# A change to a kernel

A Trainium2 kernel in raw Bass. Each change is traced through the code before it is run; then its result is given, and at the end why.

## The inputs

From the reference program:

~~~python
D_MODEL = 2048
BATCH = 1
SEQ = 256
DEPTH = 1
GLA_HEADS = 4
GLA_KEY_DIM = D_MODEL // 2
GLA_VALUE_DIM = D_MODEL
GLA_HEAD_K = GLA_KEY_DIM // GLA_HEADS
GLA_HEAD_V = GLA_VALUE_DIM // GLA_HEADS
GK_RANK = 16
GATE_LOGIT_NORMALIZER = 16.0
CHUNK = 64
CONV_WIDTH = D_MODEL
CONV_K = 3
FFN_HIDDEN = ((8 * D_MODEL + 3 * 256 - 1) // (3 * 256)) * 256
EPS = 1e-6
IN_SPLITS = [
    GLA_KEY_DIM,
    GLA_KEY_DIM,
    GLA_VALUE_DIM,
    GLA_VALUE_DIM,
    GK_RANK,
    CONV_WIDTH,
    CONV_WIDTH,
    CONV_WIDTH,
    D_MODEL,
    D_MODEL,
]
IN_COLS = int(sum(IN_SPLITS))
SPLIT_IDX = [int(i) for i in np.cumsum(IN_SPLITS)[:-1]]
HYENA_WIDTH = 1024
CONV_WIDTH_2 = 3
FILTER_EMB_DIM = 33
FILTER_HIDDEN = 64
DECAY_TARGET = 1e-2
FAST_DECAY_PCT = 0.3
SLOW_DECAY_PCT = 1.5
DECAY_SHIFT = 0.05
N_HEADS = 8
QK_NOPE_DIM = 128
QK_ROPE_DIM = 64
V_HEAD_DIM = 128
Q_LORA_RANK = 512
KV_LORA_RANK = 256
ROPE_THETA = 10000.0
Q_BLOCK = 128
ATTN_WIDTH = N_HEADS * V_HEAD_DIM
def setup_inputs(seed=0):
    out = dict(first_inputs(seed))
    for name, value in second_inputs(seed + 1).items():
        if name != "x":
            out[name + "_2"] = value
    return out
def setup_inputs(seed=0):
    import zlib
    import numpy as np
    out = dict(_drawn_inputs(seed))
    spreads = {}
    factors = {'b_gk_up': 2.764,
     'gla_norm_w': 5.776,
     'ffn_norm_w': 2.753,
     'hyena_conv_b_2': 2.846,
     'filt_b1_2': 3.19,
     'filt_b2_2': 2.746,
     'ffn_conv_b_2': 4.978}
    for name, (base, spread) in spreads.items():
        noise = np.random.default_rng([zlib.crc32(name.encode()), seed]).standard_normal(out[name].shape)
        drawn = base * np.exp(spread * noise) if base else spread * noise
        out[name] = __import__('jax').numpy.asarray(drawn.astype(out[name].dtype))
    for name, factor in factors.items():
        out[name] = (out[name] * factor).astype(out[name].dtype)
    return out
~~~

## The kernel

This version passes the check below. Parts that the changes do not touch are left out, as marked.

~~~python
from contextlib import ExitStack, contextmanager
import numpy as np
import concourse.bass as bass
from concourse import mybir
F32 = mybir.dt.float32
F32R = mybir.dt.float32r
ALU = mybir.AluOpType
ACT = mybir.ActivationFunctionType
AX = mybir.AxisListType
P = 128
D = 2048
S = 256
DT = D // P
# ... lines 14 to 17 left out
GT = FT // GROUPS
KD = GT // 2
RAW = 4
SPLIT = 2
HEADS = 4
# ... lines 23 to 42 left out
U_WO = 129
U_FF1 = 145
FF_UNITS = 2 * GT + 2 * DT
T_FF1 = 145
FF_TILES = 2 * GT + DT
class Steps:
    def __init__(self, engine, sem):
        self.engine, self.sem, self.n, self.run = engine, sem, 0, 0
# ... lines 51 to 78 left out
HY = 1024
HT = HY // P
LQ, LKV = 512, 256
QT, KVT = LQ // P, LKV // P
NH = 8
ROPE = 64
QK_SCALE = (P + ROPE) ** -0.5
# ... lines 86 to 88 left out
N_HY = 4
# ... lines 90 to 93 left out
U_WO2 = U_HY2 + 3 * HT - N_HY
# ... lines 95 to 102 left out
T_WO2 = T_HY2 + 3 * HT - N_HY
T_FF2 = T_WO2 + DT
V_LAT = 3 * DT + FT
V_MIX = V_LAT + DT
V_PRE = V_MIX + DT
# ... lines 108 to 110 left out
def build_program(nc, d, out):
    ctx = ExitStack()
    with ctx:
# ... lines 114 to 119 left out
        w_hi = at("w_hi", 32 * KB, [P, SPLIT, 2048], F32R)
        w_lo = at("w_lo", 48 * KB, [P, SPLIT, 2048], F32R)
        h = at("h", 64 * KB, [P, DT, S])
        xa = at("xa", 80 * KB, [P, DT, 2 * S], F32R)
        misc = 112 * KB
        small = at("small", misc, [P, 2, S])
        tmp = at("tmp", misc + 2 * KB, [P, 4, S])
# ... lines 127 to 146 left out
        xb = at("xb", A + 32 * KB, [P, DT, 2 * S], F32R)
# ... lines 148 to 158 left out
        xh = at("xh", A, [P, 3 * HT, S])
        q_n = at("q_n", A + 24 * KB, [P, NH, S])
# ... lines 161 to 169 left out
        rstd1 = at("rstd1", A + 73 * KB + 512, [P, S])
# ... lines 171 to 196 left out
        mix_f = at("mix_f", A + 53 * KB, [P, DT, S])
# ... lines 198 to 203 left out
        late_sqs = at("late_sqs", A + 16 * KB, [P, DT, S])
# ... lines 205 to 208 left out
        acc = ctx.enter_context(nc.psum_tensor("acc", [P, 4, 512], F32))
        aux = ctx.enter_context(nc.psum_tensor("aux", [P, 4, 512], F32))
        def sem(name):
            return ctx.enter_context(nc.semaphore(name))
# ... lines 213 to 216 left out
        hi_made = sem("hi_made")
        lo_made = sem("lo_made")
        hi_used = sem("hi_used")
        lo_used = sem("lo_used")
        small_made = sem("small_made")
        acc_free = sem("acc_free")
        op_f32 = sem("op_f32")
        op_hi = sem("op_hi")
        op_lo = sem("op_lo")
# ... lines 226 to 228 left out
        sums_done = sem("sums_done")
        var_made = sem("var_made")
        std_made = sem("std_made")
        dve_step = sem("dve_step")
# ... lines 233 to 254 left out
        x1_made = sem("x1_made")
# ... lines 256 to 283 left out
        filt_win = sem("filt_win")
        k_spec_made = sem("k_spec_made")
        k_copied = sem("k_copied")
        u_ready = sem("u_ready")
        u_turned = sem("u_turned")
        u_copied = sem("u_copied")
        u_spec_made = sem("u_spec_made")
        spec_used = sem("spec_used")
        spec_ready = sem("spec_ready")
# ... lines 293 to 298 stand in the diff
        pre_pool = sem("pre_pool")
        late_sq = sem("late_sq")
        folded = sem("folded")
        fin_scaled = sem("fin_scaled")
        fin_sum = sem("fin_sum")
        fin_sum_pool = sem("fin_sum_pool")
        def column(name, tile):
            return vec[:, bass.ds(VEC[name] + tile, 1)]
        def bank(t):
            return (t + 3) % 4
        def hyena_unit(n):
            u, t = (U_HY + n, T_HY + n) if n < N_HY else (U_HY2 + n - N_HY, T_HY2 + n - N_HY)
            return u, t, n + HT if n < 2 * HT else n - 2 * HT
# ... lines 312 to 314 left out
        def _(sp):
# ... lines 316 to 318 left out
            def unit(u, run, src, index, width):
                if u >= RAW:
                    sp.wait_ge(lo_made, run + (u - (RAW - 1)))
                sp.dma_start(raw[:, u % RAW, 0:width], src[index]).then_inc(raw_loaded[u % RAW], 16)
            def load(u0, src, n, width):
                with sp.Fori(0, n // 4) as i:
                    for j in range(4):
                        unit(u0 + j, 4 * i, src, 4 * i + j, width)
            load_x(0)
            for u in range(5):
                unit(u, 0, d["w_in"], u, 2048)
# ... lines 330 to 332 left out
            load(U_WO, d["w_out"], 16, 2048)
# ... lines 334 to 336 left out
            sp.wait_ge(op_lo, 2 * DT)
            sp.dma_start(rope[:], d["rope"]).then_inc(tables_loaded, 16)
            sp.dma_start(rot[:], d["rot"]).then_inc(tables_loaded, 16)
            for n in range(QT + KVT + 1 + N_HY):
                unit(U_LAT + n, 0, d["w_in_2"], n, 2048)
# ... lines 342 to 347 left out
            sp.wait_ge(lo_used, U_HY2)
# ... lines 349 to 373 left out
        def _(act):
# ... lines 375 to 382 left out
            def split(u, run=0):
                if k_blocks(u, run) is None:
                    return
                kt = k_blocks(u, run)
                act.wait_ge(raw_loaded[u % RAW], run * 4 + 16 * (u // RAW + 1))
                if u >= SPLIT:
                    act.wait_ge(hi_used, run + (u - 1))
                    act.wait_ge(lo_made, run + (u - 1))
                act.activation(w_hi[:, u % SPLIT, 0:kt * P], raw[:, u % RAW, 0:kt * P], ACT.Copy).then_inc(hi_made, 1)
            def mixed(t, run, done, n=1):
                b = bank(t)
                act.wait_ge(lo_used, done)
                act.wait_ge(acc_free, run + (t + (3 if n == 1 else 4)))
                if n == 1:
                    act.activation(small[:, b % 2], acc[:, b, S:2 * S], ACT.Copy).then_inc(small_made, 1)
                else:
                    act.activation(small[:], acc[:, b:b + 2, S:2 * S], ACT.Copy).then_inc(small_made, 2)
# ... lines 400 to 405 left out
            for g in range(4):
                act.wait_ge(op_f32, 4 * g + 4)
                act.activation(xa[:, 4 * g:4 * g + 4, 0:S], xf[:, 4 * g:4 * g + 4], ACT.Copy).then_inc(op_hi, 4)
# ... lines 409 to 412 left out
            def gates(piece):
# ... lines 414 to 427 left out
                if piece == 12:
                    step.wait()
                    act.activation(e_nb[:], e_nb[:], ACT.Exp, scale=-1.0 / GATE_NORM).then_inc(gate_out, 1)
# ... lines 431 to 441 left out
            def stage_values(hd):
                settle()
                act.activation(v_s[:], qkv[:, bass.ds(hd * 4 + 16, 4)], ACT.Copy).then_inc(v_staged, 1)
            def head_part(hd, slot, last):
                if slot == 0:
                    act.wait_ge(turned, hd * 3 + 1)
                    act.activation(ke_tok[:], aux[0:CH, 0:2], ACT.Copy).then_inc(tok_made, 1)
                if slot < 2:
                    act.wait_ge(turned, hd * 3 + (slot + 2))
                    act.activation(v_tok[:, 2 * slot:2 * slot + 2], aux[0:CH, 2:4], ACT.Copy).then_inc(tok_made, 1)
                if 2 <= slot < 6:
# ... lines 453 to 455 left out
                    act.activation(qkv[:, bass.ds(hd * 4 + 16, 4), n * CH:(n + 1) * CH],
                                   aux[:, 1 - n % 2, 0:4 * CH], ACT.Copy).then_inc(o_read, 1)
# ... lines 458 to 483 left out
            with act.Fori(0, DT // 2) as i:
                for p in range(2):
# ... lines 486 to 491 left out
                    act.wait_ge(op_f32, 2 * i + (DT + 1 + p))
                    settle()
                    act.activation(xb[:, bass.ds(2 * i + p, 1), 0:S], yb[:, bass.ds(2 * i + p, 1)], ACT.Copy).then_inc(op_hi, 1)
            with act.Fori(0, DT // 4) as i:
                for j in range(4):
# ... lines 497 to 499 left out
                    act.wait_ge(op_f32, 4 * i + (2 * DT + 1 + j))
                    settle()
                    act.activation(xa[:, bass.ds(4 * i + j, 1), 0:S], tmp[:, 2], ACT.Copy).then_inc(op_hi, 1)
            for g in range(GROUPS):
                u0, t0 = U_FF1 + g * FF_UNITS, T_FF1 + g * FF_TILES
                v0, g0 = 3 * DT + g * GT, 2 * DT + 2 + g * GT
                def gated(run, pairs, ahead=0):
                    for p in range(2):
# ... lines 508 to 517 left out
                        act.wait_ge(op_f32, pairs + (v0 + 1 + p))
                        settle()
                        act.activation(hid[:, bass.ds(pairs + p, 1), 0:S], tmp[:, 3], ACT.Copy).then_inc(op_hi, 1)
# ... lines 521 to 529 left out
                def down(run, tiles):
                    for j in range(4):
# ... lines 532 to 534 left out
                        if g == GROUPS - 1:
                            act.wait_ge(op_f32, tiles + (3 * DT + FT + 1 + j))
                            settle()
                            act.activation(xa[:, bass.ds(tiles + j, 1), 0:S], tmp[:, 2], ACT.Copy).then_inc(op_hi, 1)
# ... lines 539 to 552 left out
            def stage_heads(i):
                act.activation(qh[:], q_n[:, 2 * i:2 * i + 2], ACT.Copy).then_inc(head_q, 1)
                act.activation(kh[:], k_n[:, 2 * i:2 * i + 2], ACT.Copy).then_inc(head_q, 1)
            def mixer_part(s):
                if s == 0:
                    act.wait_ge(var_made, HEADS + 6)
                    act.activation(lat_r[:], lat_r[:], ACT.Sqrt).then_inc(std_made, 2)
                if s == 2:
                    for n, (a, b) in enumerate(LATENTS):
                        act.wait_ge(lat_norm, n + 1)
                        act.activation((cq_s if n == 0 else ckv_s)[:, :, 0:S], lat[:, a:b], ACT.Copy).then_inc(lat_hi, 1)
                if s == 4:
                    act.wait_ge(acc_free, T_UV + 4)
                    stage_heads(0)
                if 5 <= s < 13:
                    i = (s - 5) // 2
                    for e in range(2):
                        if s % 2:
                            act.wait_ge(attn_peak, 2 * i + (e + 1))
                            for c in range(2):
                                act.activation(prob[:, e, c], aux[:, e, c * S:(c + 1) * S], ACT.Exp, bias=peak[:, e, c:c + 1],
                                               scale=QK_SCALE, accum_out=rows[:, e, c:c + 1]).then_inc(attn_exp, 1)
                        else:
                            act.wait_ge(attn_turned, 2 * i + (e + 1))
                            act.activation(prob_t[:, e], aux[:, 2 - 2 * e], ACT.Copy).then_inc(attn_probt, 1)
# ... lines 578 to 583 left out
                if s in (16, 17):
                    for n in (2 * (s - 16), 2 * (s - 16) + 1):
                        act.wait_ge(k_spec_made, n + 1)
                        act.activation(spec[:, :, n // 2, n % 2 * 512:n % 2 * 512 + 512], aux[:, n % 2 * 2:n % 2 * 2 + 2],
                                       ACT.Copy).then_inc(k_copied, 1)
                if s == 18:
                    for c in range(2):
                        act.wait_ge(u_turned, c + 1)
                        act.activation(u_tok[:, c], aux[:, 2 * c:2 * c + 2], ACT.Copy).then_inc(u_copied, 1)
                if s == 21:
                    act.wait_ge(spec_ready, 4)
# ... lines 595 to 600 stand in the diff
                if s == 24:
                    act.wait_ge(conv_done, 2)
                    act.activation(mix_sq2[:, 6:8], xh[:, 2 * HT + 6:3 * HT], ACT.Square).then_inc(mix_squared, 1)
                    act.wait_ge(lo_used, U_WO2)
# ... lines 605 to 611 stand in the diff
                mixer_part(n)
                split(u + 2)
                mixed(t, 0, u + 1)
                if n == N_HY - 1:
                    t = T_UQ
                    for u in range(U_UQ, U_UV):
                        split(u + 2)
                        for c in range(4):
                            if c < 3:
# ... lines 621 to 623 left out
                    for u in range(U_UV, U_HY2):
                        split(u + 2)
                        for c in range(2):
                            act.wait_ge(lo_used, u + 1)
                            act.activation(v2[:, c, (u - U_UV) * 512:(u - U_UV + 1) * 512], acc[:, bank(t)], ACT.Copy)\
                               .then_inc(small_made, 2 if t == T_HY2 - 2 else 1)
                            t += 1
            mixer_part(3 * HT)
            with act.Fori(0, DT // 4) as i:
                for j in range(4):
                    split(U_WO2 + j + 2, 4 * i)
                    mixed(T_WO2 + j, 4 * i, 4 * i + (U_WO2 + j + 1))
            root(HEADS + 9)
            for g in range(4):
                act.wait_ge(op_f32, V_PRE + 4 * g + 4)
                act.activation(xa[:, 4 * g:4 * g + 4, 0:S], pre_a[:, 4 * g:4 * g + 4], ACT.Copy).then_inc(op_hi, 4)
            split(U_FF2 + 2)
            for g in range(4):
                act.wait_ge(x1_made, 4 + g + 1)
                act.activation(late_sqs[:, 4 * g:4 * g + 4], h[:, 4 * g:4 * g + 4], ACT.Square).then_inc(late_sq, 1)
            split(U_FF2 + 3)
            root(HEADS + 10)
            prepare(ACT.Gelu_apprx_tanh)
            for g in range(GROUPS):
                u0, t0 = U_FF2 + g * FF_UNITS, T_FF2 + g * FF_TILES
                v0, g0 = V_FF2 + g * GT, G_FF2 + g * GT
                def gated(run, pairs, ahead=1, last=False):
                    for p in range(2):
                        u, t = u0 + 2 * p, t0 + 2 * p
# ... lines 653 to 659 left out
                        act.wait_ge(op_f32, pairs + (v0 + 1 + p))
                        settle()
                        act.activation(hid[:, bass.ds(pairs + p, 1), 0:S], tmp[:, 3], ACT.Copy).then_inc(op_hi, 1)
# ... lines 663 to 670 left out
                def down(run, tiles):
                    for j in range(4):
                        split(u1 + 2 * j + 2, run)
                        split(u1 + 2 * j + 3, run)
                        mixed(t1 + j, tiles, run + (u1 + 2 * j + 2))
                with act.Fori(0, DT // 4 - 1) as i:
                    down(8 * i, 4 * i)
                down(2 * DT - 8, DT - 4)
            root(HEADS + 11)
        @block.gpsimd
        def _(pool):
            def sums_of_squares(free, base, first, source, square):
                pool.wait_ge(sums_done, free)
                pool.memset(ssum[:], 0.0).then_inc(pool_step, 1)
                with pool.Fori(0, DT) as i:
# ... lines 686 to 690 left out
            def fold(tiles, made, made_at, number):
                for g in range(1, 4):
                    pool.wait_ge(made, made_at + g + 1)
                    if g > 1:
                        pool.wait_ge(folded, number + g - 1)
                    pool.tensor_tensor(tiles[:, 0:4], tiles[:, 0:4], tiles[:, 4 * g:4 * g + 4], ALU.add).then_inc(folded, 1)
            fold(sq_all, sums_made, 0, 0)
            pool.memset(ssum[:], 0.0).then_inc(pool_step, 1)
            with pool.Fori(0, DT) as i:
# ... lines 700 to 704 left out
            pool.wait_ge(sums_done, 2)
            pool.memset(ssum[:], 0.0).then_inc(pool_step, 1)
            pool.memset(ssum2[:], 0.0).then_inc(pool_step, 1)
            with pool.Fori(0, DT) as i:
                for k, (total, tile) in enumerate(((ssum, tmp[:, 3]), (ssum2, h[:, bass.ds(i, 1)]))):
                    pool.wait_ge(h_new, 2 * i + (2 * DT + 1 + k))
                    pool.wait_ge(pool_step, 4 * i + (POOL_WO + 2 + 2 * k))
                    pool.tensor_tensor(sq[:], tile, tile, ALU.mult).then_inc(pool_step, 1)
                    pool.wait_ge(pool_step, 4 * i + (POOL_WO + 3 + 2 * k))
                    pool.tensor_tensor(total[:], total[:], sq[:], ALU.add).then_inc(pool_step, 1)
            pool.wait_ge(rstd1_made, 1)
            for g in range(4):
# ... lines 717 to 722 stand in the diff
            pool.tensor_tensor(b, b, r_post[:].rearrange("p (a s) -> p a s", a=1).broadcast_to([P, 4, S]), ALU.mult).then_inc(pre_pool, 1)
            pool.wait_ge(pre_pool, 1)
            pool.tensor_tensor(a, a, b, ALU.add).then_inc(pre_pool, 1)
            fold(late_sqs, late_sq, 0, 3)
            sums_of_squares(4, POOL_WO2, 5 * DT, ff_out, sq)
            for g in range(2):
                pool.wait_ge(fin_scaled, g + 1)
                hg = h[:, 4 * g:4 * g + 4]
                pool.tensor_tensor(hg, hg, ff_out[:, 4 * g:4 * g + 4], ALU.add).then_inc(fin_sum_pool, 1)
        @block.vector
        def _(dve):
            step = Steps(dve, dve_step)
            def split(u, run=0):
                if k_blocks(u, run) is None:
                    return
                kt = k_blocks(u, run)
                dve.wait_ge(hi_made, run + (u + 1))
                if u >= SPLIT:
                    dve.wait_ge(lo_used, run + (u - 1))
                dve.tensor_tensor(w_lo[:, u % SPLIT, 0:kt * P], raw[:, u % RAW, 0:kt * P],
                                  w_hi[:, u % SPLIT, 0:kt * P], ALU.subtract).then_inc(lo_made, 1)
            def total(t, run, n=1):
                b = bank(t)
# ... lines 746 to 748 left out
                if n == 1:
                    dve.tensor_tensor(tmp[:, b % 2], acc[:, b, 0:S], small[:, b % 2], ALU.add).then_inc(acc_free, 1)
                else:
                    dve.tensor_tensor(tmp[:, 0:2], acc[:, b:b + 2, 0:S], small[:], ALU.add).then_inc(acc_free, 2)
                dve.wait_ge(acc_free, run + (t + n + 4))
            rstd2 = rstd[:].rearrange("p (a s) -> p a s", a=1).broadcast_to([P, 2, S])
# ... lines 755 to 757 left out
            def norm(sums, number, source, width):
                dve.wait_ge(sums_done, sums)
                dve.tensor_scalar(scale2[:], source, 1.0 / width, EPS, ALU.mult, ALU.add).then_inc(var_made, 1)
                dve.wait_ge(std_made, number)
            dve.engine_nop().then_inc(acc_free, 4)
            dve.wait_ge(vec_loaded, 16)
            for g in range(4):
                dve.wait_ge(x_loaded[g], 16)
                for m in range(4 * g, 4 * g + 4):
                    dve.tensor_scalar(xf[:, m], h[:, m], column("mix_norm_w", m), None, ALU.mult).then_inc(op_f32, 1)
                dve.wait_ge(op_hi, 4 * g + 4)
                dve.tensor_tensor(xa[:, 4 * g:4 * g + 4, S:2 * S], xf[:, 4 * g:4 * g + 4],
                                  xa[:, 4 * g:4 * g + 4, 0:S], ALU.subtract).then_inc(op_lo, 4)
# ... lines 771 to 819 left out
            for j in range(1, 17):
                q_k_v(j, 0)
                if j == 1:
                    step.wait()
                    dve.engine_nop().then_inc(gkl_made, 1)
# ... lines 825 to 829 left out
            dve.engine_nop().then_inc(qkv_made, 1)
# ... lines 831 to 893 left out
            with step.loop(DT // 2, 6) as i:
                for p in range(2):
# ... lines 896 to 907 left out
                    dve.tensor_tensor(yb[:, m], yb[:, m], tmp[:, 2], ALU.add).then_inc(op_f32, 1)
                    dve.wait_ge(op_hi, 2 * i + (DT + 1 + p))
                    dve.tensor_tensor(xb[:, m, S:2 * S], yb[:, m], xb[:, m, 0:S], ALU.subtract).then_inc(op_lo, 1)
            with step.loop(DT // 4, 0) as i:
                for j in range(4):
                    u, m = U_WO + j, bass.ds(4 * i + j, 1)
                    total(u, 4 * i)
                    dve.tensor_tensor(h[:, m], h[:, m], tmp[:, bank(u) % 2], ALU.add).then_inc(h_new, 1)
                    dve.wait_ge(h_new, 4 * i + (j + 1))
                    dve.tensor_scalar(tmp[:, 2], h[:, m], column("ffn_norm_w", 4 * i + j), None, ALU.mult).then_inc(op_f32, 1)
                    dve.wait_ge(op_hi, 4 * i + (2 * DT + 1 + j))
                    dve.tensor_tensor(xa[:, m, S:2 * S], tmp[:, 2], xa[:, m, 0:S], ALU.subtract).then_inc(op_lo, 1)
                    split(u + 2, 4 * i)
            for g in range(GROUPS):
                u0, t0 = U_FF1 + g * FF_UNITS, T_FF1 + g * FF_TILES
                v0, g0 = 3 * DT + g * GT, 2 * DT + 2 + g * GT
                def gated(run, pairs, ahead=0):
                    for p in range(2):
# ... lines 926 to 933 left out
                        dve.tensor_tensor(tmp[:, 3], tmp[:, 2], tmp[:, 1], ALU.mult).then_inc(op_f32, 1)
                        dve.wait_ge(op_hi, pairs + (v0 + 1 + p))
                        dve.tensor_tensor(hid[:, m, S:2 * S], tmp[:, 3], hid[:, m, 0:S], ALU.subtract).then_inc(op_lo, 1)
# ... lines 937 to 947 left out
                def down(run, tiles):
                    for j in range(4):
# ... lines 950 to 952 left out
                        if g < GROUPS - 1:
                            dve.tensor_tensor(h[:, m], h[:, m], tmp[:, bank(t) % 2], ALU.add).then_inc(h_new, 1)
                        else:
                            dve.wait_ge(pool_step, 4 * tiles + (POOL_WO - 1 + 4 * j))
                            dve.tensor_tensor(tmp[:, 3], h[:, m], tmp[:, bank(t) % 2], ALU.add).then_inc(h_new, 1)
                            dve.wait_ge(h_new, 2 * tiles + (2 * DT + 1 + 2 * j))
                            dve.tensor_scalar(h[:, m], tmp[:, 3], column("final_norm_w", tiles + j), None, ALU.mult).then_inc(h_new, 1)
                            dve.wait_ge(h_new, 2 * tiles + (2 * DT + 2 + 2 * j))
                            dve.tensor_scalar(tmp[:, 2], h[:, m], column("pre_mix_gain", tiles + j), None, ALU.mult).then_inc(op_f32, 1)
                            dve.wait_ge(op_hi, tiles + (3 * DT + FT + 1 + j))
                            dve.tensor_tensor(xa[:, m, S:2 * S], tmp[:, 2], xa[:, m, 0:S], ALU.subtract).then_inc(op_lo, 1)
# ... lines 964 to 967 left out
            def inverse_root(number, into):
                dve.wait_ge(std_made, number)
                step(dve.reciprocal(into[:], scale2[:]))
                step.wait()
# ... lines 972 to 974 left out
            dve.wait_ge(sums_done, 3)
            dve.tensor_scalar(scale2[:], aux[:, 0, 0:S], 1.0 / D, EPS, ALU.mult, ALU.add).then_inc(var_made, 1)
            inverse_root(HEADS + 3, rstd1)
            dve.engine_nop().then_inc(rstd1_made, 1)
# ... lines 979 to 986 left out
            for j in range(U_HY - U_LAT):
                total(T_LAT + j, 0)
                dst = lat[:, j] if j < QT + KVT else k_p[:, 0]
                dve.tensor_tensor(dst, tmp[:, bank(T_LAT + j) % 2], rstd[:], ALU.mult).then_inc(lat_f32, 1)
# ... lines 991 to 993 left out
            def latent_projections():
                t = T_UQ
                for u in range(U_UQ, U_UV):
                    for c in range(4):
# ... lines 998 to 1000 left out
                        dve.tensor_tensor(dst, acc[:, bank(t), 0:S], small[:, bank(t) % 2], ALU.add).then_inc(acc_free, 1)
# ... lines 1002 to 1006 left out
                dve.engine_nop().then_inc(acc_free, T_HY2 - T_UV)
            def rotary():
                dve.wait_ge(tables_loaded, 32)
                for n, x in enumerate((q_p, k_p)):
                    tiles = NH // 2 if n == 0 else 1
# ... lines 1012 to 1018 left out
                    dve.tensor_tensor(x[:], x[:], tmp[:, 0:tiles], ALU.add).then_inc(roped, 1)
# ... lines 1020 to 1024 left out
            def read_heads(i):
                dve.wait_ge(attn_out, 2 * i + 2)
                dve.tensor_copy(q_n[:, 2 * i:2 * i + 2], aux[:, 3]).then_inc(attn_read, 2)
# ... lines 1028 to 1082 left out
            def convolved(c):
                dve.wait_ge(conv_made, c // 2 * 2 + 2)
                y = xh[:, 2 * HT + c]
                dve.scalar_tensor_tensor(y, y, column("hyena_bias", c), aux[:, c // 2, c % 2 * S:(c % 2 + 1) * S],
                                         ALU.mult, ALU.add).then_inc(conv_biased, 1)
            def gated_conv(a, b):
                step.wait()
                y = xh[:, 2 * HT + a:2 * HT + b]
                dve.tensor_tensor(y, y, xh[:, a:b], ALU.mult).then_inc(conv_done, 1)
            def half_variance(n):
                dve.wait_ge(mix_summed, n + 1)
# ... lines 1094 to 1102 stand in the diff
                dve.tensor_tensor(xa[:, 4 * g:4 * g + 4, S:2 * S], mix_f[:, 4 * g:4 * g + 4],
                                  xa[:, 4 * g:4 * g + 4, 0:S], ALU.subtract).then_inc(op_lo, 4)
            def mixer_part(s):
                if s == 0:
                    for n, (a, b) in enumerate(LATENTS):
                        dve.wait_ge(lat_summed, n + 1)
                        dve.tensor_scalar(lat_r[:, n], aux[:, n, 0:S], 1.0 / ((b - a) * P), EPS, ALU.mult, ALU.add).then_inc(var_made, 1)
                    dve.wait_ge(std_made, HEADS + 6)
                    step(dve.reciprocal(lat_r[:], lat_r[:]))
                if s == 1:
                    step.wait()
                    for n, (a, b) in enumerate(LATENTS):
                        for k in range(a, b):
                            gain = column("kv_norm_gain" if n else "q_norm_gain", k - a)
                            last = dve.scalar_tensor_tensor(lat[:, k], lat[:, k], gain, lat_r[:, n], ALU.mult, ALU.mult)
# ... lines 1118 to 1141 left out
                if s == 16:
                    step.wait()
                    u = xh[:, 2 * HT:3 * HT]
                    dve.tensor_tensor(u, u, xh[:, HT:2 * HT], ALU.mult).then_inc(u_ready, 1)
                if s in (19, 20):
                    spectra(2 * (s - 19))
                    spectra(2 * (s - 19) + 1)
                if s in (21, 22):
                    if s == 21:
                        dve.wait_ge(u_ready, 1)
                    for c in range(4 * (s - 21), 4 * (s - 20)):
                        convolved(c)
                if s == 22:
                    dve.wait_ge(conv_biased, HT)
# ... lines 1156 to 1168 stand in the diff
                    normed(2)
                    normed(3)
                    normed_low(2)
                    normed_low(3)
# ... lines 1173 to 1179 stand in the diff
                step(dve.tensor_scalar(xh[:, k], tmp[:, 2], column("hyena_conv_w", k + 3 * HT), column("hyena_conv_b", k),
                                       ALU.mult, ALU.add))
                step.wait()
                step(dve.scalar_tensor_tensor(xh[:, k, 1:S], tmp[:, 2, 0:S - 1], column("hyena_conv_w", k),
                                              xh[:, k, 1:S], ALU.mult, ALU.add))
                step.wait()
                step(dve.scalar_tensor_tensor(xh[:, k, 0:S - 1], tmp[:, 2, 1:S], column("hyena_conv_w", k + 6 * HT),
                                              xh[:, k, 0:S - 1], ALU.mult, ALU.add))
                if n == N_HY - 1:
                    latent_projections()
            mixer_part(3 * HT)
            dve.wait_ge(op_lo, V_MIX + DT)
            dve.wait_ge(x1_made, 4)
            with step.loop(DT // 4, 8) as i:
                for j in range(4):
                    m, t, k = bass.ds(4 * i + j, 1), T_WO2 + j, 4 * i + j
                    total(t, 4 * i)
                    dve.tensor_copy(branch[:, m], tmp[:, bank(t) % 2]).then_inc(h_new, 1)
                    step(dve.tensor_scalar(pre_b[:, m], tmp[:, bank(t) % 2], column("post_mix_gain", k), column("pre_ffn_gain", k),
                                           ALU.mult, ALU.mult))
                    step(dve.tensor_scalar(pre_a[:, m], h[:, m], column("pre_ffn_gain", k), None, ALU.mult))
                    split(U_WO2 + j + 2, 4 * i)
            norm(4, HEADS + 9, aux[:, 0, 0:S], D)
            step(dve.reciprocal(r_post[:], scale2[:]))
            step.wait()
            dve.engine_nop().then_inc(post_ready, 1)
            def second_stream(g):
# ... lines 1207 to 1209 left out
                dve.tensor_tensor(a, a, b, ALU.add).then_inc(op_f32, 4)
            def second_low(g):
                dve.wait_ge(op_hi, V_PRE + 4 * g + 4)
                dve.wait_ge(op_f32, V_PRE + 4 * g + 4)
                dve.tensor_tensor(xa[:, 4 * g:4 * g + 4, S:2 * S], pre_a[:, 4 * g:4 * g + 4],
                                  xa[:, 4 * g:4 * g + 4, 0:S], ALU.subtract).then_inc(op_lo, 4)
# ... lines 1216 to 1221 left out
            dve.engine_nop().then_inc(op_f32, 4)
            second_low(2)
            second_low(3)
            for g in range(4):
# ... lines 1226 to 1229 left out
                dve.tensor_tensor(hg, hg, branch[:, 4 * g:4 * g + 4], ALU.add).then_inc(x1_made, 1)
# ... lines 1231 to 1236 left out
            for g in range(GROUPS):
                u0, t0 = U_FF2 + g * FF_UNITS, T_FF2 + g * FF_TILES
                v0, g0 = V_FF2 + g * GT, G_FF2 + g * GT
                def gated(run, pairs, ahead=0):
                    for p in range(2):
# ... lines 1242 to 1256 left out
                        dve.tensor_tensor(tmp[:, 3], tmp[:, 2], tmp[:, 1], ALU.mult).then_inc(op_f32, 1)
                        dve.wait_ge(op_hi, pairs + (v0 + 1 + p))
                        dve.tensor_tensor(hid[:, m, S:2 * S], tmp[:, 3], hid[:, m, 0:S], ALU.subtract).then_inc(op_lo, 1)
# ... lines 1260 to 1265 left out
                def down(run, tiles):
                    for j in range(4):
                        t, m = t1 + j, bass.ds(tiles + j, 1)
                        split(u1 + 2 * j + 2, run)
                        if g == 0:
                            dve.wait_ge(small_made, tiles + (t + 1))
                            dve.tensor_tensor(ff_out[:, m], acc[:, bank(t), 0:S], small[:, bank(t) % 2], ALU.add).then_inc(acc_free, 1)
                        else:
                            total(t, tiles)
                            dve.tensor_tensor(ff_out[:, m], ff_out[:, m], tmp[:, bank(t) % 2], ALU.add).then_inc(h_new, 1)
                        split(u1 + 2 * j + 3, run)
                with dve.Fori(0, DT // 4 - 1) as i:
                    down(8 * i, 4 * i)
                down(2 * DT - 8, DT - 4)
            norm(6, HEADS + 11, aux[:, 0, 0:S], D)
            step(dve.reciprocal(rstd[:], scale2[:]))
            step.wait()
            for g in range(4):
                for m in range(4 * g, 4 * g + 4):
                    step(dve.scalar_tensor_tensor(ff_out[:, m], ff_out[:, m], column("post_ffn_gain", m), rstd[:], ALU.mult, ALU.mult))
                step.wait()
                if g < 2:
                    dve.engine_nop().then_inc(fin_scaled, 1)
# ... lines 1289 to 1292 left out
        def _(pe):
            def high(u, run, bnk, x, kt, k0=0, first=True, ready=None):
                pe.wait_ge(hi_made, run + (u + 1))
                for k in range(kt):
                    if ready and k in ready:
                        pe.wait_ge(op_lo, ready[k])
                    last = pe.matmul(acc[:, bnk], w_hi[:, u % SPLIT, k * P:(k + 1) * P], x[:, k0 + k],
                                     start=first and k == 0, stop=False)
                last.then_inc(hi_used, 1)
            def low(u, run, bnk, x, kt, k0=0, final=True):
                pe.wait_ge(lo_made, run + (u + 1))
                for k in range(kt):
                    last = pe.matmul(acc[:, bnk, S:2 * S], w_lo[:, u % SPLIT, k * P:(k + 1) * P], x[:, k0 + k, 0:S],
                                     start=False, stop=final and k == kt - 1)
                last.then_inc(lo_used, 1)
            def unit(u, run, t, trun, x, ready=None):
# ... lines 1309 to 1314 stand in the diff
                return {0: v0 + 12, 12: v0 + 13, 13: v0 + 14, 14: v0 + 15, 15: v0 + 16}
            def column_sums(dst, tiles):
                for k, tile in enumerate(tiles):
                    last = pe.matmul(dst, ones[:], tile, start=(k == 0), stop=(k == len(tiles) - 1))
                return last
            unit(0, 0, 0, 0, xa, ready={4 * g: 4 * g + 4 for g in range(4)})
            unit(1, 0, 1, 0, xa)
            pe.wait_ge(consts_loaded, 5 * 16)
            pe.wait_ge(folded, 3)
            column_sums(aux[:, 0, 0:S], [sq_all[:, m] for m in range(4)]).then_inc(sums_done, 1)
            unit(2, 0, 2, 0, xa)
# ... lines 1326 to 1331 left out
            unit(3, 0, 3, 0, xa)
            unit(4, 0, 4, 0, xa)
            with pe.Fori(1, 8) as i:
                for j in range(1, 5):
                    unit(j, 4 * i, j, 4 * i, xa)
# ... lines 1337 to 1342 left out
            def head_part(hd, slot):
# ... lines 1344 to 1355 left out
                if slot == 1:
# ... lines 1357 to 1359 left out
                    for n in range(NCH):
                        tok = slice(n * CH, (n + 1) * CH)
# ... lines 1362 to 1364 left out
                if 2 <= slot < 6:
                    n = slot - 2
                    tok = slice(n * CH, (n + 1) * CH)
# ... lines 1368 to 1389 left out
                    for t in range(4):
                        last = pe.matmul(aux[:, 1, 0:S], ones[:], v_s[:, t], start=(t == 0), stop=(t == 3))
                    last.then_inc(head_done, 1)
            with pe.Fori(0, HEADS) as hd:
                for p in range(8):
                    head_part(hd, p)
                    for u in (U_CONV + 2 * p, U_CONV + 2 * p + 1):
                        unit(u, 16 * hd, u, 16 * hd, xa)
# ... lines 1398 to 1406 stand in the diff
                    for j in range(4):
                        unit(u0 + j, 0, t0 + j, 0, xa, ready=late(2 * DT) if j == 0 else None)
                        if j == 0:
                            pe.wait_ge(pool_step, POOL_WO)
                            pe.matmul(aux[:, 0, 0:S], ones[:], ssum[:], start=True, stop=True).then_inc(sums_done, 1)
                first = 1 if g == 0 else 0
                with pe.Fori(first, GT // 2) as i:
                    for j in range(4):
                        unit(u0 + j, 4 * i, t0 + j, 4 * i, xa)
                u1, t1, v1 = u0 + 2 * GT, t0 + 2 * GT, 3 * DT + g * GT
                with pe.Fori(0, DT // 4) as i:
                    for j in range(4):
                        u, b = u1 + 2 * j, bank(t1 + j)
                        pe.wait_ge(acc_free, 4 * i + (t1 + j + 1))
                        for half in range(2):
                            ready = {0: v1 + KD} if half == 0 else {0: v1 + 2 * KD - 1, KD - 1: v1 + 2 * KD}
                            high(u + half, 8 * i, b, hid, KD, half * KD, half == 0, ready if j == 0 else None)
                            low(u + half, 8 * i, b, hid, KD, half * KD, half == 1)
            for j in range(U_HY - U_LAT):
                unit(U_LAT + j, 0, T_LAT + j, 0, xa, ready=None if j else late(V_LAT))
                if j == 0:
                    pe.wait_ge(pool_step, POOL_FF1)
                    column_sums(aux[:, 0, 0:S], [ssum[:]])
                    column_sums(aux[:, 0, S:2 * S], [ssum2[:]]).then_inc(sums_done, 1)
            def latent_projections():
                t = T_UQ
                for u in range(U_UQ, U_UV):
                    x, kt = (cq_s, QT) if u < U_UK else (ckv_s, KVT)
                    pe.wait_ge(lat_lo, 1 if u < U_UK else 2)
                    pe.wait_ge(hi_made, u + 1)
                    for c in range(4):
                        pe.wait_ge(acc_free, t + c + 1)
                        for k in range(kt):
                            w = slice(k * 512 + c * P, k * 512 + (c + 1) * P)
                            last = pe.matmul(acc[:, bank(t + c)], w_hi[:, u % SPLIT, w], x[:, k], start=(k == 0), stop=False)
                    last.then_inc(hi_used, 1)
                    pe.wait_ge(lo_made, u + 1)
                    for c in range(4):
                        for k in range(kt):
                            w = slice(k * 512 + c * P, k * 512 + (c + 1) * P)
                            last = pe.matmul(acc[:, bank(t + c), S:2 * S], w_lo[:, u % SPLIT, w], x[:, k, 0:S],
                                             start=False, stop=(k == kt - 1))
                        last.then_inc(lo_used if c == 3 else quarter_made, 1)
                    t += 4
                for u in range(U_UV, U_HY2):
                    pe.wait_ge(acc_free, t + 2)
                    pe.wait_ge(hi_made, u + 1)
# ... lines 1454 to 1459 left out
                    last.then_inc(hi_used, 1)
                    pe.wait_ge(lo_made, u + 1)
# ... lines 1462 to 1465 left out
                    last.then_inc(lo_used, 1)
                    t += 2
            def rotation():
                pe.wait_ge(tables_loaded, 32)
                pe.wait_ge(acc_free, T_UK + 4)
# ... lines 1471 to 1512 left out
            def mixer_part(s):
                if s == 0:
                    for n, (a, b) in enumerate(LATENTS):
                        pe.wait_ge(lat_squared, b)
                        column_sums(aux[:, n, 0:S], [mix_sq[:, k] for k in range(a, b)]).then_inc(lat_summed, 1)
# ... lines 1518 to 1550 left out
                if s == 18:
                    pe.wait_ge(k_copied, 4)
                    pe.wait_ge(u_ready, 1)
                    for c in range(2):
                        for k in range(HT):
                            last = pe.transpose(aux[:, 2 * c + k // 4, k % 4 * P:(k % 4 + 1) * P],
                                                xh[:, 2 * HT + k, c * P:(c + 1) * P], ident[:])
# ... lines 1558 to 1565 left out
                if s in (21, 22):
                    pe.wait_ge(spec_ready, 4)
                    for c in range(4 * (s - 21), 4 * (s - 20)):
# ... lines 1569 to 1572 left out
                        last.then_inc(conv_made, 1)
                if s == 22:
                    pe.wait_ge(conv_biased, 4)
                    pe.wait_ge(mix_squared, 1)
                    column_sums(aux[:, 0, 0:S], [mix_sq2[:, HT + k] for k in range(HT)]).then_inc(mix_summed, 1)
                if s == 24:
                    for k in range(HT):
                        pe.wait_ge(mix_squared, 2 if k < 6 else 3)
                        last = pe.matmul(aux[:, 1, 0:S], ones[:], mix_sq2[:, k], start=(k == 0), stop=(k == HT - 1))
                    last.then_inc(mix_summed, 1)
            for n in range(3 * HT):
                u, t, _ = hyena_unit(n)
                mixer_part(n)
                unit(u, 0, t, 0, xa)
# ... lines 1587 to 1607 stand in the diff
                u1, t1, v1 = u0 + 2 * GT, t0 + 2 * GT, V_FF2 + g * GT
                with pe.Fori(0, DT // 4) as i:
                    for j in range(4):
                        u, b = u1 + 2 * j, bank(t1 + j)
                        pe.wait_ge(acc_free, 4 * i + (t1 + j + 1))
                        for half in range(2):
                            ready = {0: v1 + KD} if half == 0 else {0: v1 + 2 * KD - 1, KD - 1: v1 + 2 * KD}
                            high(u + half, 8 * i, b, hid, KD, half * KD, half == 0, ready if j == 0 else None)
                            low(u + half, 8 * i, b, hid, KD, half * KD, half == 1)
            pe.wait_ge(pool_step, POOL_WO2 + 1 + 2 * DT)
            column_sums(aux[:, 0, 0:S], [ssum[:]]).then_inc(sums_done, 1)
def _layout(i):
# ... lines 1620 to 1638 left out
    qk = np.stack([blocks(x).reshape(HEADS, 2, P, D) for x in (q, k)], 1).reshape(-1, P, D)
# ... lines 1640 to 1709 left out
~~~

## The check

Each version is built for the chip and then run in the instruction-level simulator with its race detector on. The run must end, and the outputs must be finite and agree with the reference within bounds. A version can fail by a data race, a semaphore race, a deadlock, NaN or inf, wrong values, a read of memory that it has not written, or a refusal by the build. The simulator fills memory that was never written with NaN and refuses most reads of bytes that still belong to an earlier tile. The race detector takes semaphore waits and drains, with what follows from them, as order. Queue order serves between TensorE's matmuls and transposes, except in the row-tile case below; on another engine it does not order a compute instruction's write after an earlier compute instruction's read, whatever the distance. It also counts as data races, when nothing orders them, two engines on one PSUM bank and 32-partition quadrant, reads included; two matmuls from different row tiles of one tiling mode into one bank and quadrant; and two Pool instructions in which different Q7 cores both read or both write the same 16 partitions, the cores being counted from each operand's start partition. A wait on an engine's compute instruction covers its earlier compute instructions. Most reads of SBUF or PSUM bytes last written under another tensor's name are refused, padding included.

## Change 1, to the kernel above

~~~diff
--- before.py
+++ after.py
@@ -293,6 +293,9 @@
         conv_made = sem("conv_made")
         conv_biased = sem("conv_biased")
         conv_done = sem("conv_done")
+        attn_gained = sem("attn_gained")
+        attn_factor = sem("attn_factor")
+        attn_normed = sem("attn_normed")
         mix_squared = sem("mix_squared")
         mix_summed = sem("mix_summed")
         post_ready = sem("post_ready")
@@ -595,6 +598,9 @@
                     act.activation(mix_sq2[:, HT:2 * HT], q_n[:], ACT.Square).then_inc(mix_squared, 1)
                 if s == 22:
                     root(HEADS + 7)
+                    for k in range(HT):
+                        act.wait_ge(mix_squared, 1)
+                        act.activation(q_n[:, k], q_n[:, k], ACT.Copy, scale=column("attn_out_gain", k)).then_inc(attn_gained, 1)
                 if s == 23:
                     act.wait_ge(conv_done, 1)
                     act.activation(mix_sq2[:, 0:6], xh[:, 2 * HT:2 * HT + 6], ACT.Square).then_inc(mix_squared, 1)
@@ -605,7 +611,10 @@
                     for g in range(4):
                         if g == 1:
                             root(HEADS + 8)
-                        act.wait_ge(op_f32, V_MIX + 4 * g + 4)
+                        if g < 2:
+                            act.wait_ge(attn_normed, g + 1)
+                        else:
+                            act.wait_ge(op_f32, V_MIX + 4 * g + 4)
                         act.activation(xa[:, 4 * g:4 * g + 4, 0:S], mix_f[:, 4 * g:4 * g + 4], ACT.Copy).then_inc(op_hi, 4)
             for n in range(3 * HT):
                 u, t, _ = hyena_unit(n)
@@ -717,6 +726,13 @@
                 hg = h[:, 4 * g:4 * g + 4]
                 factor = rstd1[:].rearrange("p (a s) -> p a s", a=1).broadcast_to([P, 4, S])
                 pool.tensor_tensor(hg, hg, factor, ALU.mult).then_inc(x1_made, 1)
+            pool.wait_ge(attn_factor, 1)
+            pool.wait_ge(attn_gained, HT)
+            pool.wait_ge(conv_made, HT)
+            for g in range(2):
+                tiles = slice(4 * g, 4 * g + 4)
+                factor = rstd1[:].rearrange("p (a s) -> p a s", a=1).broadcast_to([P, 4, S])
+                pool.tensor_tensor(mix_f[:, tiles], q_n[:, tiles], factor, ALU.mult).then_inc(attn_normed, 1)
             sums_of_squares(3, POOL_FF1, 4 * DT, branch, sq2)
             pool.wait_ge(post_ready, 1)
             a, b = pre_a[:, 12:16], pre_b[:, 12:16]
@@ -1094,9 +1110,8 @@
                 dve.tensor_scalar(scale2[:], aux[:, n, 0:S], 1.0 / HY, EPS, ALU.mult, ALU.add).then_inc(var_made, 1)
             def normed(g):
                 for m in range(4 * g, 4 * g + 4):
-                    k = m % HT
-                    y, gain = (q_n[:, k], "attn_out_gain") if m < HT else (xh[:, 2 * HT + k], "hyena_out_gain")
-                    dve.scalar_tensor_tensor(mix_f[:, m], y, column(gain, k), tmp[:, 3 - m // HT], ALU.mult, ALU.mult).then_inc(op_f32, 1)
+                    dve.scalar_tensor_tensor(mix_f[:, m], xh[:, HT + m], column("hyena_out_gain", m - HT), tmp[:, 2],
+                                             ALU.mult, ALU.mult).then_inc(op_f32, 1)
             def normed_low(g):
                 dve.wait_ge(op_hi, V_MIX + 4 * g + 4)
                 dve.wait_ge(op_f32, V_MIX + 4 * g + 4)
@@ -1156,13 +1171,15 @@
                     gated_conv(0, 6)
                     half_variance(0)
                 if s == 23:
-                    inverse_root(HEADS + 7, tmp[:, 3])
+                    inverse_root(HEADS + 7, rstd1)
+                    dve.engine_nop().then_inc(attn_factor, 1)
                 if s == 24:
                     gated_conv(6, 8)
-                    normed(0)
+                    split(U_WO2 + 1)
+                    dve.wait_ge(attn_normed, 2)
+                    dve.engine_nop().then_inc(op_f32, HT)
+                    normed_low(0)
                     half_variance(1)
-                    normed(1)
-                    normed_low(0)
                     normed_low(1)
                     dve.wait_ge(conv_done, 2)
                     inverse_root(HEADS + 8, tmp[:, 2])
@@ -1173,7 +1190,8 @@
             for n in range(3 * HT):
                 u, t, k = hyena_unit(n)
                 mixer_part(n)
-                split(u + 2)
+                if n < 3 * HT - 1:
+                    split(u + 2)
                 total(t, 0)
                 step(dve.tensor_tensor(tmp[:, 2], tmp[:, bank(t) % 2], rstd[:], ALU.mult))
                 step.wait()
@@ -1309,6 +1327,27 @@
                 pe.wait_ge(acc_free, trun + (t + 1))
                 high(u, run, bank(t), x, DT, ready=ready)
                 low(u, run, bank(t), x, DT)
+            def first_two(u, t, x, v0, groups):
+                for start, end in groups:
+                    pe.wait_ge(op_lo, v0 + end)
+                    for j in range(2):
+                        if start == 0:
+                            pe.wait_ge(acc_free, t + j + 1)
+                            pe.wait_ge(hi_made, u + j + 1)
+                        for k in range(start, end):
+                            last = pe.matmul(acc[:, bank(t + j)], w_hi[:, (u + j) % SPLIT, k * P:(k + 1) * P], x[:, k],
+                                             start=(k == 0), stop=False)
+                        if end == DT:
+                            last.then_inc(hi_used, 1)
+                        if start == 0:
+                            pe.wait_ge(lo_made, u + j + 1)
+                        for k in range(start, end):
+                            last = pe.matmul(acc[:, bank(t + j), S:2 * S], w_lo[:, (u + j) % SPLIT, k * P:(k + 1) * P],
+                                             x[:, k, 0:S], start=False, stop=(k == DT - 1))
+                        if end == DT:
+                            last.then_inc(lo_used, 1)
+            QUARTERS = ((0, 4), (4, 8), (8, 12), (12, 16))
+            SINGLES = ((0, 12), (12, 14), (14, 15), (15, 16))
             def settle():
                 pe.sem_inc(pe_settled, 1)
             def late(v0):
@@ -1398,9 +1437,12 @@
             with pe.Fori(0, DT // 2) as i:
                 for j in range(4):
                     unit(U_OUT + j, 4 * i, U_OUT + j, 4 * i, xa)
-            with pe.Fori(0, DT // 4) as i:
+            first_two(U_WO, U_WO, xb, DT, SINGLES)
+            unit(U_WO + 2, 0, U_WO + 2, 0, xb)
+            unit(U_WO + 3, 0, U_WO + 3, 0, xb)
+            with pe.Fori(1, DT // 4) as i:
                 for j in range(4):
-                    unit(U_WO + j, 4 * i, U_WO + j, 4 * i, xb, ready=late(DT) if j == 0 else None)
+                    unit(U_WO + j, 4 * i, U_WO + j, 4 * i, xb)
             for g in range(GROUPS):
                 u0, t0 = U_FF1 + g * FF_UNITS, T_FF1 + g * FF_TILES
                 if g == 0:
@@ -1587,21 +1629,22 @@
                 if n == N_HY - 1:
                     latent_projections()
             mixer_part(3 * HT)
-            with pe.Fori(0, DT // 4) as i:
+            first_two(U_WO2, T_WO2, xa, V_MIX, QUARTERS)
+            unit(U_WO2 + 2, 0, T_WO2 + 2, 0, xa)
+            unit(U_WO2 + 3, 0, T_WO2 + 3, 0, xa)
+            with pe.Fori(1, DT // 4) as i:
                 for j in range(4):
-                    unit(U_WO2 + j, 4 * i, T_WO2 + j, 4 * i, xa,
-                         ready={4 * g: V_MIX + 4 * g + 4 for g in range(4)} if j == 0 else None)
+                    unit(U_WO2 + j, 4 * i, T_WO2 + j, 4 * i, xa)
             pe.wait_ge(pool_step, POOL_WO2)
             column_sums(aux[:, 0, 0:S], [ssum[:]]).then_inc(sums_done, 1)
             for g in range(GROUPS):
                 u0, t0 = U_FF2 + g * FF_UNITS, T_FF2 + g * FF_TILES
                 if g == 0:
-                    for j in range(4):
-                        unit(u0 + j, 0, t0 + j, 0, xa,
-                             ready={4 * g_: V_PRE + 4 * g_ + 4 for g_ in range(4)} if j == 0 else None)
-                        if j == 2:
-                            pe.wait_ge(folded, 6)
-                            column_sums(aux[:, 0, 0:S], [late_sqs[:, k] for k in range(4)]).then_inc(sums_done, 1)
+                    first_two(u0, t0, xa, V_PRE, QUARTERS)
+                    unit(u0 + 2, 0, t0 + 2, 0, xa)
+                    pe.wait_ge(folded, 6)
+                    column_sums(aux[:, 0, 0:S], [late_sqs[:, k] for k in range(4)]).then_inc(sums_done, 1)
+                    unit(u0 + 3, 0, t0 + 3, 0, xa)
                 with pe.Fori(1 - g, GT // 2) as i:
                     for j in range(4):
                         unit(u0 + j, 4 * i, t0 + j, 4 * i, xa)
~~~

### Trace

1. The hunks, in order.
- Semaphores `attn_gained`, `attn_factor`, `attn_normed` are added.
- ACT, s == 22: eight in-place `q_n` copies scaled by `attn_out_gain`.
- ACT, s == 24: groups 0 and 1 wait on `attn_normed` in place of `op_f32`.
- Pool: two products `q_n * rstd1` into `mix_f[:, 0:8]`, placed after the four `x1_made` products.
- DVE `normed`: Hyena tiles only.
- DVE s == 23: the root goes to `rstd1` instead of `tmp[:, 3]`, then a nop on `attn_factor`. s == 24: reordered, with `split(U_WO2 + 1)` and an `op_f32` nop of 8.
- DVE loop: the split at n = 23 is dropped.
- PE: `first_two` interleaves two units over banks of `acc`. It is used at U_WO, U_WO2 and U_FF2, with the Fori loops starting at 1.

2. ACT scaling. `act.wait_ge(mix_squared, 1)` follows the Square of `q_n` on the same engine, so the Square's read ends before `q_n` is overwritten. Earlier ACT reads in `stage_heads` are covered too. The scale is a [P,1] column; the Trainium skill (ScalarE: Activation LUTs) allows a per-partition scale operand. Eight increments match Pool's `wait_ge(attn_gained, HT)`, HT = 1024/128 = 8. The product is gain times q_n, later times the root, as before. Legal and ordered.

3. Values in `normed`. For m = 8, `xh[:, HT + m]` is tile 16 = 2*HT + 0; for m = 15 it is tile 23. The gain index is 0..7, and `tmp[:, 3 - m // HT]` was `tmp[:, 2]` there. The printed calls left are `normed(2)` and `normed(3)`. Same values.

4. Can s == 24 deadlock? DVE runs `gated_conv(6, 8)`, which gives `conv_done` 2. ACT then squares tiles 6:8, waits on `lo_used` U_WO2 and copies group 0 after `attn_normed` 1. Pool needs `attn_factor` (s == 23), `attn_gained` 8 (s == 22) and `conv_made` 8, none of which waits on s == 24. DVE waits `attn_normed` 2 and raises `op_f32` by 8, the number formerly given by `normed(0)` and `normed(1)`. `normed_low(0)` needs `op_hi` V_MIX + 4, from ACT group 0. Next, `half_variance(1)` needs `mix_summed` 2 from PE, which needs `mix_squared` 3 from ACT. ACT's `root(HEADS + 8)` precedes group 1, and DVE's `half_variance(1)` precedes `normed_low(1)`, so no cycle forms.

5. The moved split. At n = 23, u = U_WO2 - 1, so the dropped call was `split(U_WO2 + 1)`, now made in s == 24. It needs `hi_made` U_WO2 + 2, which ACT gives in its n = 23 trip before `mixer_part(24)`, and `lo_used` U_WO2, which PE's unit at n = 23 gives. That unit needs `lo_made` U_WO2, from the split at n = 21. `first_two` then finds both units made. The count of `lo_made` is unchanged.

6. `first_two`. For t and t + 1 the banks are distinct, since `bank(t)` is (t + 3) % 4. Each bank's only start is at k == 0 in the high matmul, which covers all 512 columns; every low matmul has start=False and adds to columns 256..511. One group's `first_mm` therefore never clears the other's bits. `acc_free` t + 1 and t + 2 are the old values. `hi_used` rises for j = 0, then j = 1, at end == 16, and `lo_used` likewise.

7. The readiness tables. SINGLES waits DT + 12, 14, 15, 16 for k ranges ending at 12, 14, 15, 16, at least as strict as `late(DT)`. QUARTERS waits v0 + 4, 8, 12, 16, as the old dictionaries did. At U_FF2, both units' splits come from the last trip of the WO2 loop (`split(U_WO2 + j + 2, 4 * i)`, j = 2 and 3). ACT's `split(U_FF2 + 2)` stands after all four `op_hi` groups, so it does not hold back the quarters. At U_WO and U_WO2 the loops' first trip runs by hand (units 0..3), then i = 1..3, 12 units: 16 in all. At U_FF2 `folded` 6 is still waited before its column sums. No fault here.

8. Pool's write to `mix_f[:, 0:8]`, A + 53 to 61 KB. Which earlier users of those bytes are ordered? `conv_made` 8 covers PE's convolution reads, `attn_gained` 8 covers ACT through s == 22, `attn_factor` covers DVE through s == 23. The address of `mix_sq2`, which ACT and PE still use at s == 23 and 24, is left out, so an overlap with it cannot be formed. The readers of `mix_f` wait: ACT on `attn_normed` g + 1, DVE on `attn_normed` 2.

9. The reused `rstd1`. Old use: `inverse_root(HEADS + 3, rstd1)` on DVE, nop on `rstd1_made`, then Pool reads it four times in `pool.tensor_tensor(hg, hg, factor, ALU.mult).then_inc(x1_made, 1)`. New use: DVE overwrites it at s == 23 by `step(dve.reciprocal(into[:], scale2[:]))`. What orders the overwrite after Pool's fourth read? Only a wait that sees `x1_made` 4 can, since Pool raises nothing else between `rstd1_made` and its new `wait_ge(attn_factor, 1)`.

10. Search for that order. DVE's printed wait `dve.wait_ge(x1_made, 4)` stands after `mixer_part(3 * HT)`, later than s == 23. ACT's printed waits on `x1_made` are 5 and up, later still. Before the reciprocal at s == 23 DVE waits on `std_made` (ACT's root of `half_variance(0)`); that chain goes back to `mix_summed` on PE and `mix_squared` on ACT, and through the convolution semaphores. None of the printed links includes Pool's `x1_made`. The new Pool waits run the other way: they hold Pool until DVE has written. `rstd1_made` orders DVE's old write before the reads, not the reads before the new write.

11. Could elapsed time close it? Four Pool products are normally over long before s == 23, but the engines run their own streams and synchronise only by semaphores (Trainium Architecture page). The check counts waits and drains, not distance in time. The former target `tmp[:, 3]` had Pool's reads behind DVE's `sums_done` wait; `rstd1` has no such link. Some DVE, ACT and PE lines between are left out, and a wait on `x1_made` there would close the gap. The printed wait of 4 after the mixer suggests that DVE had not waited for it before.

12. The new reads of `rstd1` themselves are good: `inverse_root` ends with `step.wait()` before the `attn_factor` nop, and its last writer's name is `rstd1`. The later ACT write to `late_sqs` (A + 16 to 32 KB, over `q_n`) waits on `x1_made` 5, which DVE raises after its wait on `attn_normed` 2. That one closes.

13. Weighing. Semaphore counts, PSUM groups, values and the deadlock paths close. What stays open is the write-after-read on `rstd1`: DVE's reciprocal at s == 23 against Pool's four `h` products, with no printed wait on `x1_made` before it. With a detector that goes by waits, this is reported on any schedule. The doubt that remains is a wait in a left-out line. The forecast is a data race on `rstd1`.

Verdict before the run: it fails with a data race (chance of passing: 30 in 100).

### Result

The version failed with a data race.

~~~text
RaceCondition: Single-core race (core 0)
WRITE(rstd1_97) without proper synchronization with prior op READ(rstd1_97) which is Pool instruction #111, but this WRITE is only synchronized with Pool instructions through #107.
Prior Instruction I-3355 :  PL TensorTensor out=[dt.float32@h_52_set+3072:[[4096, 128], [1, 1024]]] in=[dt.float32@h_52_set+3072:[[4096, 128], [1, 1024]], dt.float32@rstd1_97_set:[[256, 128], [0, 4], [1, 256]]] op=AluOpType.mult  update:S[x1_made]++1
Current Instruction I-6294 : DVE Reciprocal wait:S[std_made]>=11 out=[dt.float32@rstd1_97_set:[[256, 128], [1, 256]]] in=[dt.float32@scale2_57_set:[[256, 128], [1, 256]]]  update:S[dve_step]++1
~~~

## Trying a fix

Steps 9 and 10 found it: I-6294 is the DVE reciprocal into `rstd1`, I-3355 the fourth `h` product, Pool #111, while DVE is synchronised only through #107. Ordering `x1_made` 4 before that reciprocal repairs it; waiting there keeps the new target.

~~~diff
--- before.py
+++ after.py
@@ -1172,4 +1172,5 @@
                     half_variance(0)
                 if s == 23:
+                    dve.wait_ge(x1_made, 4)
                     inverse_root(HEADS + 7, rstd1)
                     dve.engine_nop().then_inc(attn_factor, 1)
~~~

The wait covers all four Pool reads of `rstd1` before the overwrite. Pool raises `x1_made` to 4 after `rstd1_made` and before its wait on `attn_factor`, so no cycle forms; DVE's own increments come later. No count or space changes. The remaining risk is a fault that the first one hid, most likely Pool's early write of `mix_f[:, 4:8]` over bytes of a tensor whose address is left out. A pass is more likely than not. Chance of passing: 77 in 100.

The patched version passed the check.

The run confirms that the wait closes the race on `rstd1` and that no second fault shows in the simulator; the patched version was not run on a chip. The patch cures the fault and keeps the whole change. It gives up DVE's freedom to reach the s == 23 root before Pool's `h` products end. A wait for `x1_made` 4 on ACT before `root(HEADS + 7)` should give the same order through `std_made`, but it was not run. The forecast's risk on `mix_f[:, 4:8]` was a guess at left-out lines, and no race was reported there.

## Why change 1 failed

The deciding rule is the check's: waits and drains give order, elapsed time does not. Before the change the root went to `tmp[:, 3]`, so this part of the mixer left `rstd1` alone. The Trainium skill (Trainium Architecture) says that engines synchronise only through semaphores and that unsynced access to the same memory is a real hazard, so on a chip `h` could be scaled wrongly if Pool were late.

The trace in hindsight. The forecast was right, and steps 9 and 10 decided it. Step 11 left open a wait in the left-out lines; the message settles that none covers the last product. Step 8's possible overlap with `mix_sq2` rested on a left-out line; the patched version, which keeps that line, passed with no fault reported there in the simulator. The deadlock, PSUM group and count checks of steps 4 to 7 are borne out by that version too.

When a change reuses a buffer as the target of a new write, look for a wait or a drain, or an order that follows from them, that covers the last readers of its old contents, on other engines and on the writer's own (among compute instructions, only between TensorE's matmuls and transposes, except across row tiles, does queue order serve); a semaphore that announces the old write to those readers, or a new wait that holds the reader, does not order the reads before the new write.
